# A change to a kernel

A Trainium2 kernel in raw Bass. Each change is traced through the code before it is run; then its result is given, and at the end why.

## The inputs

From the reference program:

~~~python
D_MODEL = 1024
BATCH = 1
SEQ = 1024
DEPTH = 1
DEC_BATCH = 1
DEC_SEQ = 64
PAST_LEN = 128
CHUNK = 64
N_MEM = 256
N_BRANCHES = 3
A_HEADS = 6
A_KV_HEADS = 2
HEAD_DIM = 128
ROT_DIM = HEAD_DIM // 4
IDX_HEADS = 8
IDX_DIM = 64
IDX_ROT_DIM = IDX_DIM // 4
TOPK_MAX = 256
Q_BLOCK = 128
B_HEADS = 6
B_KEY_DIM = 128
B_VAL_DIM = 128
C_HEADS = 4
C_HEAD_DIM = 128
A_WIDTH = A_HEADS * HEAD_DIM
B_WIDTH = B_HEADS * B_VAL_DIM
C_WIDTH = C_HEADS * C_HEAD_DIM
D_FF = 4 * D_MODEL
ROPE_THETA = 500000.0
EPS = 1e-6
IN_WIDTHS = (
    A_HEADS * HEAD_DIM,
    A_KV_HEADS * HEAD_DIM,
    A_KV_HEADS * HEAD_DIM,
    IDX_HEADS * IDX_DIM,
    IDX_DIM,
    IDX_HEADS,
    B_HEADS * B_KEY_DIM,
    B_HEADS * B_KEY_DIM,
    B_HEADS * B_VAL_DIM,
    B_HEADS * B_VAL_DIM,
    C_WIDTH,
    N_BRANCHES * D_MODEL,
)
IN_WIDTH = sum(IN_WIDTHS)
kernel_name = "dsa_hgrn2_memory_gated_streaming_encoder_step"
_drawn_inputs = setup_inputs
def setup_inputs(seed: int = 0) -> dict:
    key = jax.random.key(seed)
    ks = jax.random.split(key, 24)
    def nrm(k, shape, scale=1.0):
        return jax.random.normal(k, shape, jnp.float32) * scale
    def gain(k, shape):
        return 1.0 + 0.05 * jax.random.normal(k, shape, jnp.float32)
    return {
        'x_prompt': nrm(ks[0], (BATCH, SEQ, D_MODEL)),
        'x_sample': nrm(ks[1], (DEC_BATCH, DEC_SEQ, D_MODEL)),
        'cache_k': nrm(ks[2], (DEPTH, DEC_BATCH, PAST_LEN, A_KV_HEADS, HEAD_DIM)),
        'cache_v': nrm(ks[3], (DEPTH, DEC_BATCH, PAST_LEN, A_KV_HEADS, HEAD_DIM)),
        'cache_idx_k': nrm(ks[4], (DEPTH, DEC_BATCH, PAST_LEN, IDX_DIM)),
        'state_hgrn': nrm(ks[5], (DEPTH, DEC_BATCH, B_HEADS, B_KEY_DIM, B_VAL_DIM)),
        'cache_mem_k': nrm(ks[6], (DEPTH, DEC_BATCH, N_MEM, C_HEADS, C_HEAD_DIM)),
        'cache_mem_v': nrm(ks[7], (DEPTH, DEC_BATCH, N_MEM, C_HEADS, C_HEAD_DIM)),
        'mem_prompt': nrm(ks[8], (BATCH, N_MEM, D_MODEL)),
        'w_in': nrm(ks[9], (DEPTH, D_MODEL, IN_WIDTH), D_MODEL ** -0.5),
        'w_mem_kv': nrm(ks[10], (DEPTH, D_MODEL, 2 * C_WIDTH), D_MODEL ** -0.5),
        'mem_norm_gain': gain(ks[11], (DEPTH, D_MODEL)),
        'hgrn_lb_logits': nrm(ks[12], (DEPTH + 1, B_HEADS * B_KEY_DIM), 0.5),
        'hgrn_norm_gain': gain(ks[13], (DEPTH, B_HEADS, B_VAL_DIM)),
        'w_out_a': nrm(ks[14], (DEPTH, A_WIDTH, D_MODEL), A_WIDTH ** -0.5),
        'w_out_b': nrm(ks[15], (DEPTH, B_WIDTH, D_MODEL), B_WIDTH ** -0.5),
        'w_out_c': nrm(ks[16], (DEPTH, C_WIDTH, D_MODEL), C_WIDTH ** -0.5),
        'w_out': nrm(ks[17], (DEPTH, D_MODEL, D_MODEL), D_MODEL ** -0.5),
        'pre_mix_gain': gain(ks[18], (DEPTH, D_MODEL)),
        'post_mix_gain': gain(ks[19], (DEPTH, D_MODEL)),
        'pre_ffn_gain': gain(ks[20], (DEPTH, D_MODEL)),
        'post_ffn_gain': gain(ks[21], (DEPTH, D_MODEL)),
        'w_up': nrm(ks[22], (DEPTH, D_MODEL, D_FF), D_MODEL ** -0.5),
        'w_down': nrm(ks[23], (DEPTH, D_FF, D_MODEL), D_FF ** -0.5),
    }
def setup_inputs(seed=0):
    import zlib
    import numpy as np
    out = dict(_drawn_inputs(seed))
    spreads = {}
    factors = {}
    for name, (base, spread) in spreads.items():
        noise = np.random.default_rng([zlib.crc32(name.encode()), seed]).standard_normal(out[name].shape)
        drawn = base * np.exp(spread * noise) if base else spread * noise
        out[name] = __import__('jax').numpy.asarray(drawn.astype(out[name].dtype))
    for name, factor in factors.items():
        out[name] = (out[name] * factor).astype(out[name].dtype)
    return out
~~~

## The kernel

This version passes the check below. Parts that the changes do not touch are left out, as marked.

~~~python
from contextlib import ExitStack
import numpy as np
import concourse.bass as bass
from concourse import mybir
P = 128
D_MODEL, SEQ, DEC, PAST, N_MEM = 1024, 1024, 64, 128, 256
HD, IDX_D = 128, 64
A_HEADS, A_KV, IDX_HEADS, B_HEADS, C_HEADS = 6, 2, 8, 6, 4
GROUP = A_HEADS // A_KV
A_W, KV_W, IDX_W = A_HEADS * HD, A_KV * HD, IDX_HEADS * IDX_D
B_W, C_W = B_HEADS * HD, C_HEADS * HD
D_FF = 4 * D_MODEL
EPS, NEG, MASKED = 1e-6, -3.0e38, 1.0e30
TOPK_P, TOPK_S = min(256, SEQ // 4), min(256, (PAST + DEC) // 4)
T_ALL = SEQ + DEC
T_PAD = -(-T_ALL // P) * P
N_TILE = T_PAD // P
TILE_P = SEQ // P
KT = D_MODEL // P
GROUPS = [(0, 384), (384, 384), (768, T_ALL - 768)]
# ... lines 21 to 25 left out
OFF_V = OFF_K + KV_W
OFF_IQ = OFF_V + KV_W
OFF_IK = OFF_IQ + IDX_W
# ... lines 29 to 35 left out
IDX_KW = IDX_D + IDX_HEADS
F32, F32R, I32 = mybir.dt.float32, mybir.dt.float32r, mybir.dt.int32
ALU, ACT, AX = mybir.AluOpType, mybir.ActivationFunctionType, mybir.AxisListType
LEVELS = [1, 2, 4, 8, 16, 32, 64]
OFF_COS, OFF_SIN = 0, 16
OFF_ICOS, OFF_ISIN = 32, 40
ROPE_W = 48
class Shared:
    pass
class IndexBuffers:
    pass
# ... lines 47 to 55 stand in the diff
    return (i + 1) * P if i < TILE_P else PAST + DEC
BIAS_OFF = [sum(n_keys(j) for j in range(i)) for i in range(N_TILE + 1)]
def bcast(ap, n):
    return ap.unsqueeze(2).to_broadcast([ap.shape[0], ap.shape[1], n])
def bcast_mid(ap, n):
    return ap.unsqueeze(1).to_broadcast([ap.shape[0], n, ap.shape[1]])
def build(nc, io):
    with ExitStack() as ctx:
        g = Shared()
        g.nc, g.io = nc, io
        g.sb = lambda name, shape, dt=F32: ctx.enter_context(nc.sbuf_tensor(name, shape, dt))
        g.sem = lambda name: ctx.enter_context(nc.semaphore(name))
        g.ps = ctx.enter_context(nc.psum_tensor("ps", [P, 8, 512], F32))
        dram = lambda name, shape: nc.dram_tensor(name, shape, F32, kind="Internal").ap()
        g.d_q = dram("d_q", (T_ALL, A_W))
        g.d_iq = dram("d_iq", (T_ALL, IDX_W))
        g.d_ik = dram("d_ik", (T_ALL, IDX_KW))
# ... lines 73 to 78 left out
        g.d_gate = dram("d_gate", (3 * D_MODEL, T_ALL))
        g.d_y = dram("d_y", (A_W + B_W + C_W, T_ALL))
        g.d_x2 = dram("d_x2", (T_ALL, D_MODEL))
        g.ident = g.sb("ident", [P, P])
        g.gains = g.sb("gains", [P, 3, KT])
        ring_semaphores(g)
        with ExitStack() as mid:
            g.bias = mid.enter_context(nc.sbuf_tensor("bias", [P, BIAS_OFF[N_TILE]], F32))
            with ExitStack() as first:
                weight_ring(g, first, "w1")
                g.h_hi = first.enter_context(nc.sbuf_tensor("h_hi", [P, KT, T_PAD], F32R))
                g.h_lo = first.enter_context(nc.sbuf_tensor("h_lo", [P, KT, T_PAD], F32R))
# ... lines 91 to 109 left out
    sb = lambda name, dt: ctx.enter_context(g.nc.sbuf_tensor(f"{tag}_{name}", [P, 2, SLAB], dt))
    g.w_raw, g.w_hi, g.w_lo = sb("raw", F32), sb("hi", F32R), sb("lo", F32R)
# ... lines 112 to 118 left out
def load_slab(g, sp, n, src, k):
    if n >= 2:
        sp.wait_ge(g.w_split, n - 1)
    cols = src.shape[2]
    dst = g.w_raw[:, n % 2, 0:k * cols].rearrange("p (k c) -> p k c", k=k)
    sp.dma_start(dst, src).then_inc(g.w_loaded[n % 2], 16)
def round_slab(g, act, n, size):
    s = n % 2
    act.wait_ge(g.w_loaded[s], 16 * (n // 2 + 1))
    if n >= 2:
        act.wait_ge(g.w_used, n - 1)
    g.nc.scalar.activation(g.w_hi[:, s, 0:size], g.w_raw[:, s, 0:size], ACT.Copy).then_inc(g.w_rounded, 1)
# ... lines 131 to 144 left out
def w_cols(w, c0, n):
    return w[:, c0:c0 + n].rearrange("(k p) c -> p k c", p=P)
def block_norm(g, ahead):
    nc, io = g.nc, g.io
    NT = N_TILE + N_MEM // P
    with ExitStack() as ctx:
        xs = ctx.enter_context(nc.sbuf_tensor("n_x", [P, NT, D_MODEL], F32))
        junk = ctx.enter_context(nc.sbuf_tensor("n_junk", [P, D_MODEL], F32))
        ss = ctx.enter_context(nc.sbuf_tensor("n_ss", [P, NT], F32))
        rs = ctx.enter_context(nc.sbuf_tensor("n_rs", [P, NT], F32))
        x_in = g.arrived
        c_in, zeroed, squared, mean, root = (g.sem("n_const"), g.sem("n_zero"), g.sem("n_sq"),
                                             g.sem("n_mean"), g.sem("n_root"))
        scaled, turned, hi_done, lo_done = g.sem("n_scaled"), g.sem("n_turned"), g.sem("n_hi"), g.sem("n_lo")
        srcs = [io["x_prompt"][0, i * P:(i + 1) * P, :] for i in range(TILE_P)] + [io["x_sample"][0]]
        srcs += [io["mem_prompt"][0, i * P:(i + 1) * P, :] for i in range(N_MEM // P)]
        units = []
# ... lines 162 to 165 left out
        with nc.Block() as block:
# ... lines 167 to 180 left out
            def _(act):
# ... lines 182 to 192 left out
                for u, (k, which, tiles, c0, n) in enumerate(units):
# ... lines 194 to 197 left out
                    nc.scalar.activation(dst, g.ps[:, u % 8, 0:n], ACT.Copy,
                                         scale=g.gains[:, which, k:k + 1]).then_inc(hi_done, 1)
            @block.vector
            def _(dve):
# ... lines 202 to 213 left out
                for u, (k, which, tiles, c0, n) in enumerate(units):
                    dve.wait_ge(hi_done, u + 1)
                    hi = (g.h_hi, g.m_hi)[which][:, k, c0:c0 + n]
                    lo = (g.h_lo, g.m_lo)[which][:, k, c0:c0 + n]
                    nc.vector.scalar_tensor_tensor(out=lo, in0=g.ps[:, u % 8, 0:n],
                                                   scalar=g.gains[:, which, k:k + 1], in1=hi.bitcast(F32),
                                                   op0=ALU.mult, op1=ALU.subtract).then_inc(lo_done, 1)
            @block.tensor
            def _(pe):
                pe.wait_ge(c_in, 64)
                pe.wait_ge(scaled, NT)
                for u, (k, which, tiles, c0, n) in enumerate(units):
                    if u >= 8:
                        pe.wait_ge(lo_done, u - 7)
# ... lines 228 to 231 left out
                    last.then_inc(turned, 1)
def token_units(dests):
    return [(i, rows(i), dests(i)) for i in range(N_TILE)]
def row_slice(i):
    return slice(i * P, i * P + rows(i))
def feature_units(d, f0):
    return [(ft, c0, n, d[f0 + ft * P:f0 + (ft + 1) * P, c0:c0 + n]) for ft in range(2) for c0, n in GROUPS]
def kv_dest(io, prompt, sample, i):
    return io[prompt][0, 0, i * P:(i + 1) * P] if i < TILE_P else io[sample][0, 0]
# ... lines 241 to 260 stand in the diff
    w = io["w_in"][0]
    rope = (2, HD, 16, OFF_COS, OFF_SIN)
    def flat(name_p, name_s, i):
        return kv_dest(io, name_p, name_s, i).rearrange("t h d -> t (h d)")
    plan.append(SlabPlan("t", w_cols(w, OFF_K, 256), 256,
                          token_units(lambda i: [(flat("new_k_prompt", "new_k_sample", i), 0, 256)]),
# ... lines 267 to 269 left out
    def to_rows(d, off, n, func, rope=None):
        for j in range(n):
            plan.append(SlabPlan("t", w_cols(w, off + j * 256, 256), 256,
                                  token_units(lambda i: [(d[row_slice(i), j * 256:(j + 1) * 256], 0, 256)]),
                                  func, rope=rope))
# ... lines 275 to 277 left out
    to_rows(g.d_q, OFF_Q, 3, ACT.Copy, rope=rope)
# ... lines 279 to 287 left out
def block_project(g, tag, plan, with_index, ahead):
    nc, io = g.nc, g.io
    n0 = g.slab
    g.slab += len(plan)
    NB, NS = 4, 8
    coming = plan + ahead
    order = []
    for s, sl in enumerate(plan):
# ... lines 296 to 305 left out
    with ExitStack() as ctx:
# ... lines 307 to 309 left out
        cs_in, full, staged = g.sem(f"{tag}_cs_in"), g.sem(f"{tag}_full"), g.sem(f"{tag}_staged")
# ... lines 311 to 315 left out
        with nc.Block() as block:
            @block.sync
            def _(sp):
                sp.dma_start(cs[:], io["c_rope"]).then_inc(cs_in, 16)
                if ix:
                    sp.dma_start(fg.lgt[:], io["hgrn_lb_logits"].rearrange("r (h p) -> p r h", p=P),
# ... lines 322 to 327 stand in the diff
                            ft, c0, w, h = u
                            sp.wait_ge(fg.summed, n - decays[0] + 1)
                            for dst, src in ((g.d_kk, fg.kk), (g.d_cum, fg.cum)):
# ... lines 331 to 336 left out
                            sp.wait_ge(staged, n + 1)
                        if sl.kind == "t":
                            for dst, c0, c in u[2]:
# ... lines 340 to 347 stand in the diff
            def _(pool):
                pool.wait_ge(cs_in, 16)
                parts = 0
                for s, sl in enumerate(plan):
                    if s + 1 < len(coming):
# ... lines 353 to 355 left out
                    heads, width, half, co, so = sl.rope
                    for n in range(first[s], first[s + 1]):
                        i, r, _ = order[n][1]
                        x = stage[0:r, n % NS, 0:heads * width].rearrange("p (h d) -> p h d", h=heads)
                        x1, x2 = x[:, :, 0:half], x[:, :, half:2 * half]
# ... lines 361 to 364 left out
                        if parts:
                            pool.wait_ge(rope_done, parts)
                        for j, (a, b) in enumerate(((x1, cos), (x2, sin), (x2, cos), (x1, sin))):
                            last = nc.gpsimd.tensor_tensor(t[j], a, b, ALU.mult)
                        parts += 1
                        last.then_inc(rope_part, 1)
                        pool.wait_ge(rope_part, parts)
                        nc.gpsimd.tensor_tensor(x1, t[0], t[1], ALU.subtract)
                        nc.gpsimd.tensor_tensor(x2, t[2], t[3], ALU.add).then_inc(rope_done, 1)
            @block.scalar
            def _(act):
# ... lines 376 to 378 left out
                for s, sl in enumerate(plan):
                    for n in range(first[s], first[s + 1]):
                        u = order[n][1]
                        if n == first[s] + (1 if s else 0) and s + 1 < len(coming):
                            round_slab(g, act, n0 + s + 1, KT * coming[s + 1].cols)
# ... lines 384 to 390 stand in the diff
                        for n in range(first[s], first[s + 1]):
                            x = stage[:, n % NS, 0:order[n][1][2]]
                            act.wait_ge(fg.made, n - decays[0] + 1)
# ... lines 394 to 397 left out
            def _(pe):
                for s, sl in enumerate(plan):
                    w = slab_view(g, n0 + s, KT, sl.cols)
                    x = (g.m_hi, g.m_lo) if sl.mem else (g.h_hi, g.h_lo)
                    pe.wait_ge(g.w_split, n0 + s + 1)
                    for n in range(first[s], first[s + 1]):
                        u = order[n][1]
                        if n >= NB:
                            pe.wait_ge(staged, n - NB + 1)
# ... lines 407 to 414 left out
                        last.then_inc(full, 1)
# ... lines 416 to 420 left out
            if ix:
                @block.vector
                def _(dve):
                    forget_bounds(g, fg, dve)
                    index_select(g, ix, dve)
                    for s, sl in enumerate(plan):
                        if sl.kind != "decay":
                            continue
                        for n in range(first[s], first[s + 1]):
                            ft, c0, w, h = order[n][1]
# ... lines 431 to 446 left out
    sb = lambda name, shape: ctx.enter_context(g.nc.sbuf_tensor("fg_" + name, shape, F32))
# ... lines 448 to 457 left out
    V = g.nc.vector
# ... lines 459 to 463 left out
        last = V.tensor_tensor(fg.lgt[:, r, :], fg.lgt[:, r, :], fg.lmx[:], ALU.subtract)
# ... lines 465 to 479 left out
    sb = lambda name, shape: ctx.enter_context(nc.sbuf_tensor(name, shape, F32))
# ... lines 481 to 488 left out
    ix.in_, ix.turned, ix.kept, ix.scored = g.sem("ix_in"), g.sem("ix_turned"), g.sem("ix_kept"), g.sem("ix_scored")
# ... lines 490 to 493 left out
    ix.units = [(i, h, c, min(512, n_keys(i) - c)) for i in SCORED
                for c in range(0, n_keys(i), 512) for h in range(IDX_HEADS)]
    ix.turns = [("q", i) for i in range(N_TILE)] + [("k", j) for j in range(len(ix.k_tiles))]
# ... lines 497 to 500 left out
        sp.dma_start(dst, src, allow_slow_non_contiguous=True).then_inc(ix.in_, 16)
# ... lines 502 to 512 left out
    for n, (kind, j) in enumerate(ix.turns):
        bank = g.ps[:, 4 + n % IX_BANKS, :]
# ... lines 515 to 533 left out
        half = slice((h % 2) * IDX_D, (h % 2) * IDX_D + IDX_D)
        k0 = (0 if i < TILE_P else SEQ) + c
# ... lines 536 to 548 left out
    for n, (kind, j) in enumerate(ix.turns):
        bank = g.ps[:, 4 + n % IX_BANKS, :]
# ... lines 551 to 591 left out
        link(v.tensor_scalar(left, sc, bar, 0.0, ALU.is_gt, ALU.add, accum_out=cnt))
# ... lines 593 to 601 left out
YB0, YC0 = A_W, A_W + B_W
# ... lines 603 to 609 left out
def block_branches(g):
    nc, io = g.nc, g.io
    V, S, G = nc.vector, nc.scalar, nc.gpsimd
    with ExitStack() as ctx:
        sb = lambda name, shape, dt=F32: ctx.enter_context(nc.sbuf_tensor("br_" + name, shape, dt))
# ... lines 615 to 638 left out
        ms, expo = sb("ms", [P, B_HEADS]), sb("expo", [P, B_HEADS])
# ... lines 640 to 642 left out
        sem = lambda name: g.sem("br_" + name)
        k_set, mk_set, s_set, s_step = sem("k_set"), sem("mk_set"), sem("set"), sem("step")
        s_in = [sem("in0"), sem("in1")]
        t_done, t_kept = sem("t_done"), sem("t_kept")
# ... lines 647 to 686 left out
        with nc.Block() as block:
# ... lines 688 to 1040 left out
            def _(dve):
# ... lines 1042 to 1126 left out
                for n in range(N_SLOT):
# ... lines 1128 to 1145 left out
                    if slot == 1 and i < N_TILE:
                        r = rows(i)
                        for pair in range(2):
# ... lines 1149 to 1152 left out
                            V.tensor_scalar(ctop[0:r, hs], ctop[0:r, hs], -SCALE, None, ALU.mult).then_inc(c_top, 1)
# ... lines 1154 to 1159 left out
                    if slot == 2 and i < N_TILE:
# ... lines 1161 to 1163 left out
                        V.tensor_tensor(cp[0:r], cp[0:r], bcast(cden[0:r, :], N_MEM), ALU.mult).then_inc(c_norm, 1)
# ... lines 1165 to 1168 left out
                    if slot == 0 and i >= 1:
                        t = rows(i - 1)
                        dve.wait_ge(sq_done, i)
                        V.tensor_reduce(ms[0:t, :], sq[0:t, :].rearrange("p (h d) -> p h d", h=B_HEADS),
                                        AX.X, ALU.add).then_inc(ms_done, 1)
                    for pos in steps_now[1:]:
                        recur_keep(i, pos)
                    if slot == 2 and i >= 1:
                        t = rows(i - 1)
                        if i >= 2:
                            dve.wait_ge(yb_out, 16 * (i - 1))
# ... lines 1180 to 1239 stand in the diff
                    split_slab(g, pool, n0 + s, BRANCHES[b][2] * 256)
                split_slab(g, pool, n0 + len(slabs), SLAB)
# ... lines 1242 to 1272 stand in the diff
                        pe.wait_ge(gated, u - NB + 1)
                    w, y = slab_view(g, n0 + s, kt, 256), (y_hi, y_lo)
                    fs, cs = slice((f % 2) * P, (f % 2 + 1) * P), slice(c0, c0 + n)
                    three_products(pe, g.ps[:, u % NB, 0:n], lambda a, k: w[a][:, k, fs],
                                   lambda a, k: y[a][:, b % 2, k, cs], kt).then_inc(full, 1)
                    if u % 6 == 5:
                        pe.drain().then_inc(g.w_used, 1)
# ... lines 1280 to 1294 stand in the diff
                    if b == 0:
                        nc.vector.tensor_tensor(dst, ps, gt, ALU.mult).then_inc(gated, 1)
                    else:
                        if u > per_branch:
                            dve.wait_ge(summed, u - per_branch)
# ... lines 1300 to 1308 stand in the diff
    load_slab(g, sp, n, w_cols(g.io["w_out"][0], s * 256, 256), KT)
def load_up(g, sp, s, n):
    load_slab(g, sp, n, w_cols(g.io["w_up"][0], s * 256, 256), KT)
def block_out(g):
    nc, io = g.nc, g.io
    n0 = g.slab
    NSL = D_MODEL // 256
    g.slab += NSL
# ... lines 1317 to 1396 stand in the diff
                        pe.wait_ge(g.w_split, n0 + s + 1)
                    if u >= NB:
                        pe.wait_ge(kept, u - NB + 1)
                    w, c = slab_view(g, n0 + s, KT, 256), slice(i * P, (i + 1) * P)
                    three_products(pe, g.ps[:, u % NB, 0:256], lambda a, k: x[a][:, k, c],
# ... lines 1402 to 1420 stand in the diff
                    dve.wait_ge(hi_done, k + 1)
# ... lines 1422 to 1454 stand in the diff
    nc, io = g.nc, g.io
    n0 = g.slab
    N_GRP = D_FF // FF_G
    g.slab += 4 * N_GRP
    assert n0 % 2 == 0
# ... lines 1460 to 1466 left out
    with ExitStack() as ctx:
        sb = lambda name, shape, dt=F32: ctx.enter_context(nc.sbuf_tensor("ff_" + name, shape, dt))
        u_hi, u_lo = sb("u_hi", [P, FK, T_PAD], F32R), sb("u_lo", [P, FK, T_PAD], F32R)
        relu, sq = sb("relu", [P, 2, 384]), sb("sq", [P, 2, 384])
        sem = lambda name: g.sem("ff_" + name)
        (up_full, up_free, squared, sq_made, u_ready, dn_full, acc_done, group_done, zeroed) = (sem(n) for n in (
# ... lines 1473 to 1500 left out
                def split(n, slot):
                    pool.wait_ge(g.w_rounded, n + 1)
                    G.tensor_tensor(g.w_lo[:, slot, :], g.w_raw[:, slot, :], g.w_hi[:, slot, :].bitcast(F32),
                                    ALU.subtract).then_inc(g.w_split, 1)
# ... lines 1505 to 1586 left out
    nc, io = g.nc, g.io
    acc = g.big[:].rearrange("p (i c) -> p i c", c=D_MODEL)
    with ExitStack() as ctx:
        sb = lambda name, shape: ctx.enter_context(nc.sbuf_tensor("fin_" + name, shape, F32))
        gain, junk, x2, ss = sb("gain", [P, D_MODEL]), sb("junk", [P, D_MODEL]), sb("x2", [P, N_TILE, D_MODEL]), sb("ss", [P, N_TILE])
        sem = lambda name: g.sem("fin_" + name)
        gain_in, x_in = sem("gain_in"), g.arrived
        sq, v, r_, q, n_, done, out, zeroed = (sem(n) for n in ("sq", "v", "r", "q", "n", "done", "out", "zeroed"))
# ... lines 1595 to 1645 left out
    rope = np.zeros((N_TILE * P, ROPE_W), np.float32)
    for half, c, s in ((HD // 8, OFF_COS, OFF_SIN), (IDX_D // 8, OFF_ICOS, OFF_ISIN)):
# ... lines 1648 to 1666 left out
    io = {n[3:]: nc.dram_tensor(n, a.shape, _mybir.dt.from_np(a.dtype), kind="ExternalInput").ap()
          for n, a in arrays.items()}
    for name, shape in _OUTS:
        io[name] = nc.dram_tensor(f"out_{name}", shape, _mybir.dt.float32, kind="ExternalOutput").ap()
# ... lines 1671 to 1673 left out
~~~

## The check

Each version is built for the chip and then run in the instruction-level simulator with its race detector on. The run must end, and the outputs must be finite and agree with the reference within bounds. A version can fail by a data race, a semaphore race, a deadlock, NaN or inf, wrong values, a read of memory that it has not written, or a refusal by the build. The simulator fills memory that was never written with NaN and refuses most reads of bytes that still belong to an earlier tile.

## Change 1, to the kernel above

~~~diff
--- before.py
+++ after.py
@@ -47,9 +47,10 @@
 class ForgetBuffers:
     pass
 class SlabPlan:
-    def __init__(self, kind, w, cols, units, func, rope=None, mem=False):
+    def __init__(self, kind, w, cols, units, func, rope=None, mem=False, kept=None):
         self.kind, self.w, self.cols, self.units = kind, w, cols, units
         self.func, self.rope, self.mem = func, rope, mem
+        self.kept = kept or cols
 def rows(i):
     return P if i < TILE_P else DEC
 def n_keys(i):
@@ -241,20 +242,23 @@
 def plan_first(g):
     io, plan = g.io, []
     w = io["w_in"][0]
-    for j in range(2):
-        plan.append(SlabPlan("t", w_cols(w, OFF_IQ + j * 256, 256), 256,
-                              token_units(lambda i: [(g.d_iq[row_slice(i), j * 256:(j + 1) * 256], 0, 256)]),
-                              ACT.Copy, rope=(4, IDX_D, 8, OFF_ICOS, OFF_ISIN)))
-    plan.append(SlabPlan("t", w_cols(w, OFF_IK, IDX_KW), IDX_KW,
-                          token_units(lambda i: [(g.d_ik[row_slice(i), :], 0, IDX_KW),
-                                                 (kv_dest(io, "new_idx_k_prompt", "new_idx_k_sample", i), 0, IDX_D)]),
-                          ACT.Copy, rope=(1, IDX_D, 8, OFF_ICOS, OFF_ISIN)))
-    for j in range(4):
+    def memory(j):
         out = io["new_mem_k_prompt"] if j < 2 else io["new_mem_v_prompt"]
         out = out[0, 0].rearrange("n h d -> n (h d)")
         c0 = (j % 2) * 256
         units = [(i, P, [(out[i * P:(i + 1) * P, c0:c0 + 256], 0, 256)]) for i in range(N_MEM // P)]
         plan.append(SlabPlan("t", w_cols(io["w_mem_kv"][0], j * 256, 256), 256, units, ACT.Copy, mem=True))
+    for j in range(2):
+        plan.append(SlabPlan("t", w_cols(w, OFF_IQ + j * 256, 256), 256,
+                              token_units(lambda i: [(g.d_iq[row_slice(i), j * 256:(j + 1) * 256], 0, 256)]),
+                              ACT.Copy, rope=(4, IDX_D, 8, OFF_ICOS, OFF_ISIN)))
+        memory(j)
+    plan.append(SlabPlan("t", w_cols(w, OFF_IK, 256), 256,
+                          token_units(lambda i: [(g.d_ik[row_slice(i), :], 0, IDX_KW),
+                                                 (kv_dest(io, "new_idx_k_prompt", "new_idx_k_sample", i), 0, IDX_D)]),
+                          ACT.Copy, rope=(1, IDX_D, 8, OFF_ICOS, OFF_ISIN), kept=IDX_KW))
+    memory(2)
+    memory(3)
     return plan
 def plan_second(g):
     io, plan = g.io, []
@@ -322,6 +326,8 @@
                                  allow_slow_non_contiguous=True).then_inc(fg.set_, 16)
                     index_loads(g, ix, sp)
                 for s, sl in enumerate(plan):
+                    if s + 2 < len(coming):
+                        load_slab(g, sp, n0 + s + 2, coming[s + 2].w, KT)
                     for n in range(first[s], first[s + 1]):
                         u = order[n][1]
                         if sl.kind == "decay":
@@ -340,8 +346,6 @@
                                 sp.dma_start(dst, stage[0:u[1], n % NS, c0:c0 + c]).then_inc(stored[n % NS], 16)
                         else:
                             sp.dma_start(u[3], stage[:, n % NS, 0:u[2]]).then_inc(stored[n % NS], 16)
-                    if s + 2 < len(coming):
-                        load_slab(g, sp, n0 + s + 2, coming[s + 2].w, KT)
                 for j in range(NS):
                     sp.wait_ge(stored[j], 16 * per[j])
             @block.gpsimd
@@ -384,7 +388,7 @@
                         act.wait_ge(full, n + 1)
                         if n >= NS:
                             act.wait_ge(stored[n % NS], 16 * n_out[n - NS])
-                        r, c = (u[1], sl.cols) if sl.kind == "t" else (P, u[2])
+                        r, c = (u[1], sl.kept) if sl.kind == "t" else (P, u[2])
                         nc.scalar.activation(stage[0:r, n % NS, 0:c], g.ps[0:r, n % NB, 0:c],
                                              sl.func).then_inc(staged, 1)
                     if sl.kind == "decay":
@@ -1180,60 +1184,71 @@
                         for _ in range(2):
                             bank, h0 = half_unit()
                             V.tensor_copy(ybT[:, h0:h0 + H3, 0:t], bank[:, :, 0:t]).then_inc(hp_free, 1)
-BRANCHES = [("w_out_a", 0, A_HEADS), ("w_out_b", YB0, B_HEADS), ("w_out_c", YC0, C_HEADS)]
+BRANCHES = [("w_out_c", YC0, C_HEADS, 2), ("w_out_a", 0, A_HEADS, 0), ("w_out_b", YB0, B_HEADS, 1)]
 def block_gate_merge(g):
     nc, io = g.nc, g.io
     n0 = g.slab
     slabs = [(b, j) for b in range(3) for j in range(D_MODEL // 256)]
     g.slab += len(slabs)
-    units = [(s, b, 2 * j + ft, c0, n) for s, (b, j) in enumerate(slabs) for ft in range(2) for c0, n in GROUPS]
+    units = [(s, b, 2 * j + ft, c0, n) for s, (b, j) in enumerate(slabs) for c0, n in GROUPS for ft in range(2)]
     per_branch = len(units) // 3
-    pieces = [(b, k) for b in range(3) for k in range(BRANCHES[b][2])]
+    pieces = [(b, half * (BRANCHES[b][2] // 2), c0, n) for b in range(3) for c0, n in GROUPS for half in range(2)]
+    per_pieces = len(pieces) // 3
     NB, NG = 4, 4
+    early = {0: (0, 4), 2: (4, 6)}
     with ExitStack() as ctx:
         sb = lambda name, shape, dt=F32: ctx.enter_context(nc.sbuf_tensor("gm_" + name, shape, dt))
         y_hi, y_lo = sb("y_hi", [P, 2, A_HEADS, T_ALL], F32R), sb("y_lo", [P, 2, A_HEADS, T_ALL], F32R)
-        y_raw, gate, tmp = sb("y_raw", [P, 2, T_ALL]), sb("gate", [P, NG, 384]), sb("tmp", [P, 384])
+        y_raw, gate, tmp = sb("y_raw", [P, 2, A_HEADS // 2 * 384]), sb("gate", [P, NG, 384]), sb("tmp", [P, 384])
         sem = lambda name: g.sem("gm_" + name)
         y_in, hi_done, lo_done = [sem("y_in0"), sem("y_in1")], sem("hi"), sem("lo")
         gate_in = [sem(f"gate_in{j}") for j in range(NG)]
         full, gated, summed = sem("full"), sem("gated"), sem("summed")
+        def piece(m):
+            b, k0, c0, n = pieces[m]
+            nk = BRANCHES[b][2] // 2
+            raw = y_raw[:, m % 2, 0:nk * n].rearrange("p (k t) -> p k t", k=nk)
+            return raw, y_hi[:, b % 2, k0:k0 + nk, c0:c0 + n], y_lo[:, b % 2, k0:k0 + nk, c0:c0 + n]
+        def after(u):
+            b = u // per_branch
+            return per_pieces * (b + 1) + u % per_branch // 4 if u % 4 == 3 and b < 2 else None
         with nc.Block() as block:
             @block.sync
             def _(sp):
                 def load_piece(m):
-                    b, k = pieces[m]
+                    b, k0, c0, n = pieces[m]
+                    nk, row = BRANCHES[b][2] // 2, BRANCHES[b][1] + k0 * P
                     if m >= 2:
                         sp.wait_ge(lo_done, m - 1)
-                    sp.dma_start(y_raw[:, m % 2, :], g.d_y[BRANCHES[b][1] + k * P:BRANCHES[b][1] + (k + 1) * P, :]
+                    sp.dma_start(piece(m)[0], g.d_y[row:row + nk * P, c0:c0 + n].rearrange("(k p) t -> p k t", p=P)
                                  ).then_inc(y_in[m % 2], 16)
                 def load_weights(s):
                     b, j = slabs[s]
                     load_slab(g, sp, n0 + s, w_cols(io[BRANCHES[b][0]][0], j * 256, 256), BRANCHES[b][2])
+                def load_gate(u):
+                    s, b, f, c0, n = units[u]
+                    if u >= NG:
+                        sp.wait_ge(gated, u - NG + 1)
+                    row = BRANCHES[b][3] * D_MODEL + f * P
+                    sp.dma_start(gate[:, u % NG, 0:n], g.d_gate[row:row + P, c0:c0 + n]).then_inc(gate_in[u % NG], 16)
                 load_weights(0)
+                load_piece(0)
+                load_piece(1)
+                load_gate(0)
+                load_gate(1)
+                load_piece(2)
                 load_weights(1)
-                m = 0
-                for b in range(3):
-                    while m < len(pieces) and pieces[m][0] <= min(b + 1, 2) and (b > 0 or pieces[m][0] == 0):
-                        load_piece(m)
-                        m += 1
-                        if b == 0:
-                            continue
-                        break
-                    for u in range(b * per_branch, (b + 1) * per_branch):
-                        s, _, f, c0, n = units[u]
-                        if u >= NG:
-                            sp.wait_ge(gated, u - NG + 1)
-                        row = b * D_MODEL + f * P
-                        sp.dma_start(gate[:, u % NG, 0:n], g.d_gate[row:row + P, c0:c0 + n]).then_inc(gate_in[u % NG], 16)
-                        if u % 4 == 3 and m < len(pieces) and pieces[m][0] == b + 1:
-                            load_piece(m)
-                            m += 1
-                        if u % 6 == 5 and s + 2 < len(slabs):
-                            load_weights(s + 2)
-                        elif u % 6 == 5:
-                            load_out(g, sp, s + 2 - len(slabs), n0 + s + 2)
-                assert m == len(pieces)
+                for m in range(3, per_pieces):
+                    load_piece(m)
+                for u in range(2, len(units)):
+                    load_gate(u)
+                    if after(u) is not None:
+                        load_piece(after(u))
+                    s = u // 6
+                    if u % 6 == 2 and s + 2 < len(slabs):
+                        load_weights(s + 2)
+                    elif u % 6 == 2:
+                        load_out(g, sp, s + 2 - len(slabs), n0 + s + 2)
             @block.gpsimd
             def _(pool):
                 for s, (b, j) in enumerate(slabs):
@@ -1242,31 +1257,30 @@
             @block.scalar
             def _(act):
                 def split(m):
-                    b, k = pieces[m]
+                    raw, hi, _ = piece(m)
                     act.wait_ge(y_in[m % 2], 16 * (m // 2 + 1))
-                    if b == 2:
-                        act.wait_ge(full, per_branch)
-                    nc.scalar.activation(y_hi[:, b % 2, k, :], y_raw[:, m % 2, :], ACT.Copy).then_inc(hi_done, 1)
+                    nc.scalar.activation(hi, raw, ACT.Copy).then_inc(hi_done, 1)
                 round_slab(g, act, n0, BRANCHES[0][2] * 256)
-                m = 0
-                while pieces[m][0] == 0:
+                for m in range(per_pieces):
                     split(m)
-                    m += 1
-                round_slab(g, act, n0 + 1, BRANCHES[0][2] * 256)
+                    if m == 2:
+                        round_slab(g, act, n0 + 1, BRANCHES[0][2] * 256)
                 for u, (s, b, f, c0, n) in enumerate(units):
                     if u % 6 == 1 and u > 6:
+                        act.wait_ge(full, u)
                         size = BRANCHES[slabs[s + 1][0]][2] * 256 if s + 1 < len(slabs) else SLAB
                         round_slab(g, act, n0 + s + 1, size)
-                    if u % 4 == 3 and m < len(pieces) and pieces[m][0] == b + 1:
+                    if after(u) is not None:
                         act.wait_ge(full, u + 1)
-                        split(m)
-                        m += 1
+                        split(after(u))
             @block.tensor
             def _(pe):
                 for u, (s, b, f, c0, n) in enumerate(units):
                     kt = BRANCHES[b][2]
-                    if u % per_branch == 0:
-                        pe.wait_ge(lo_done, sum(BRANCHES[q][2] for q in range(b + 1)))
+                    if b == 0:
+                        pe.wait_ge(lo_done, min(per_pieces, u % 6 // 2 * 2 + 2) if u < 6 else per_pieces)
+                    elif u % per_branch == 0:
+                        pe.wait_ge(lo_done, (b + 1) * per_pieces)
                     if u % 6 == 0:
                         pe.wait_ge(g.w_split, n0 + s + 1)
                     if u >= NB:
@@ -1280,15 +1294,12 @@
             @block.vector
             def _(dve):
                 def split(m):
-                    b, k = pieces[m]
+                    raw, hi, lo = piece(m)
                     dve.wait_ge(hi_done, m + 1)
-                    nc.vector.tensor_tensor(y_lo[:, b % 2, k, :], y_raw[:, m % 2, :],
-                                            y_hi[:, b % 2, k, :].bitcast(F32), ALU.subtract).then_inc(lo_done, 1)
-                m = 0
-                while pieces[m][0] == 0:
-                    split(m)
-                    m += 1
+                    nc.vector.tensor_tensor(lo, raw, hi.bitcast(F32), ALU.subtract).then_inc(lo_done, 1)
                 for u, (s, b, f, c0, n) in enumerate(units):
+                    for m in range(*early.get(u, (0, 0))):
+                        split(m)
                     dve.wait_ge(full, u + 1)
                     dve.wait_ge(gate_in[u % NG], 16 * (u // NG + 1))
                     dst, ps, gt = g.merged[:, f, c0:c0 + n], g.ps[:, u % NB, 0:n], gate[:, u % NG, 0:n]
@@ -1300,9 +1311,8 @@
                         nc.vector.tensor_tensor(tmp[:, 0:n], ps, gt, ALU.mult).then_inc(gated, 1)
                         dve.wait_ge(gated, u + 1)
                         nc.vector.tensor_tensor(dst, dst, tmp[:, 0:n], ALU.add).then_inc(summed, 1)
-                    if u % 4 == 3 and m < len(pieces) and pieces[m][0] == b + 1:
-                        split(m)
-                        m += 1
+                    if after(u) is not None:
+                        split(after(u))
 def token_srcs(io):
     return [io["x_prompt"][0, i * P:(i + 1) * P, :] for i in range(TILE_P)] + [io["x_sample"][0]]
 def load_out(g, sp, s, n):
@@ -1317,80 +1327,106 @@
     NB = 4
     units = [(s, i) for s in range(NSL) for i in range(N_TILE)]
     spare = lambda k: g.big[:, k * D_MODEL:(k + 1) * D_MODEL]
-    gain, junk, xin, x2 = spare(0), spare(1), [spare(2), spare(3)], [spare(4), spare(5)]
+    NX = 3
+    xin, x2, junk, junk2 = [spare(j) for j in range(NX)], [spare(NX + j) for j in range(NX)], spare(6), spare(7)
+    turns = [(gr, k) for gr in range(len(GROUPS)) for k in range(KT)]
+    turn_after = {5: [0], N_TILE - 1: [1, 2]}
     with ExitStack() as ctx:
         sb = lambda name, shape: ctx.enter_context(nc.sbuf_tensor("out_" + name, shape, F32))
-        o_all = sb("o_all", [P, N_TILE, D_MODEL])
-        ss, s2 = sb("ss", [P, N_TILE]), sb("s2", [P, N_TILE])
+        o_all, gain = sb("o_all", [P, N_TILE, D_MODEL]), sb("gain", [P, D_MODEL])
+        parts, ss, s2, expo = sb("parts", [P, N_TILE, NSL]), sb("ss", [P, N_TILE]), sb("s2", [P, N_TILE]), sb("expo", [P, 1])
         sem = lambda name: g.sem("out_" + name)
-        hi_done, lo_done, full, kept = sem("hi"), sem("lo"), sem("full"), sem("kept")
-        gain_in, x_in, x2_out = sem("gain_in"), [sem("x_in0"), sem("x_in1")], [sem("x2_out0"), sem("x2_out1")]
-        sq1, v1, r1, q1, n1, x2_done, sq2, v2, r2, q2, n2 = (sem(n) for n in (
-            "sq1", "v1", "r1", "q1", "n1", "x2_done", "sq2", "v2", "r2", "q2", "n2"))
+        hi_done, lo_done, full, kept, squared = sem("hi"), sem("lo"), sem("full"), sem("kept"), sem("squared")
+        gain_in, x_in, x2_out = sem("gain_in"), [sem(f"x_in{j}") for j in range(NX)], [sem(f"x2_out{j}") for j in range(NX)]
+        sum1, r1, x2_done, sq2, r2, n2 = (sem(n) for n in ("sum1", "r1", "x2_done", "sq2", "r2", "n2"))
         t_done, t_hi, t_lo, zeroed = sem("t_done"), sem("t_hi"), sem("t_lo"), sem("zeroed")
         srcs = token_srcs(io)
-        turns = [(k, c0, n) for k in range(KT) for c0, n in GROUPS]
+        def group_turns(i):
+            return [v for v, (gr, _) in enumerate(turns) if gr in turn_after.get(i, [])]
+        def turned(v):
+            gr, k = turns[v]
+            c0, n = GROUPS[gr]
+            return k, c0, n, g.ps[:, 4 + v % 4, 0:n]
         with nc.Block() as block:
             def store(sp, i):
                 sp.wait_ge(x2_done, i + 1)
-                sp.dma_start(g.d_x2[row_slice(i), :], x2[i % 2][0:rows(i), :]).then_inc(x2_out[i % 2], 16)
+                sp.dma_start(g.d_x2[row_slice(i), :], x2[i % NX][0:rows(i), :]).then_inc(x2_out[i % NX], 16)
             @block.sync
             def _(sp):
+                sp.dma_start(gain[:], io["post_mix_gain"][0].partition_broadcast(P)).then_inc(gain_in, 16)
                 for s in range(2, NSL):
                     load_out(g, sp, s, n0 + s)
                 sp.wait_ge(lo_done, KT)
-                sp.dma_start(gain, io["post_mix_gain"][0].partition_broadcast(P)).then_inc(gain_in, 16)
                 for i in range(N_TILE):
                     r = rows(i)
-                    if i == 2:
+                    if i == NX:
                         for s in range(2):
                             load_up(g, sp, s, n0 + NSL + s)
-                    if i >= 2:
-                        sp.wait_ge(x2_done, i - 1)
-                    sp.dma_start(xin[i % 2][0:r, :], srcs[i]).then_inc(x_in[i % 2], 16)
-                    if i >= 1:
-                        store(sp, i - 1)
-                store(sp, N_TILE - 1)
-                sp.wait_ge(x2_out[0], 16 * ((N_TILE + 1) // 2))
-                sp.wait_ge(x2_out[1], 16 * (N_TILE // 2))
+                    if i >= NX:
+                        store(sp, i - NX)
+                    sp.dma_start(xin[i % NX][0:r, :], srcs[i]).then_inc(x_in[i % NX], 16)
+                for i in range(N_TILE - NX, N_TILE):
+                    store(sp, i)
+                for j in range(NX):
+                    sp.wait_ge(x2_out[j], 16 * len(range(j, N_TILE, NX)))
             @block.gpsimd
             def _(pool):
+                G = nc.gpsimd
+                G.memset(expo[:], -0.5).then_inc(zeroed, 1)
+                pool.wait_ge(zeroed, 3)
                 for s in range(1, NSL + 1):
                     split_slab(g, pool, n0 + s, SLAB)
+                def inverse_root(v, counter, done):
+                    G.tensor_scalar(v, v, 1.0 / D_MODEL, EPS, ALU.mult, ALU.add).then_inc(counter, 1)
+                    pool.wait_ge(counter, 2 * done + 1)
+                    G.tensor_tensor(v, v, expo[0:v.shape[0], :], ALU.pow).then_inc(counter, 1)
+                for j in range(N_TILE + 1):
+                    if j < N_TILE:
+                        pool.wait_ge(sum1, j + 1)
+                        inverse_root(ss[0:rows(j), j:j + 1], r1, j)
+                    if j >= 1:
+                        i, r = j - 1, rows(j - 1)
+                        pool.wait_ge(sq2, i + 1)
+                        inverse_root(s2[0:r, i:i + 1], r2, i)
+                        pool.wait_ge(r2, 2 * i + 2)
+                        G.tensor_scalar(o_all[0:r, i, :], x2[i % NX][0:r, :], s2[0:r, i:i + 1], None,
+                                        ALU.mult).then_inc(n2, 1)
             @block.scalar
             def _(act):
+                def second_square(i):
+                    r = rows(i)
+                    act.wait_ge(x2_done, i + 1)
+                    if i:
+                        act.wait_ge(sq2, i)
+                    nc.scalar.activation(junk2[0:r, :], x2[i % NX][0:r, :], ACT.Square,
+                                         accum_out=s2[0:r, i:i + 1]).then_inc(sq2, 1)
                 for k in range(KT):
                     nc.scalar.activation(g.h_hi[:, k, 0:T_ALL], g.merged[:, k, :], ACT.Copy).then_inc(hi_done, 1)
+                act.wait_ge(lo_done, KT)
                 for u, (s, i) in enumerate(units):
+                    r = rows(i)
                     if i == (1 if s else 0):
                         round_slab(g, act, n0 + s + 1, SLAB)
                     act.wait_ge(full, u + 1)
-                    nc.scalar.activation(o_all[0:rows(i), i, s * 256:(s + 1) * 256], g.ps[0:rows(i), u % NB, 0:256],
-                                         ACT.Copy).then_inc(kept, 1)
-                    if s == NSL - 1:
-                        r = rows(i)
-                        if i == 0:
-                            act.wait_ge(lo_done, KT)
-                        act.wait_ge(kept, u + 1)
-                        if i:
-                            act.wait_ge(sq2, i)
-                        nc.scalar.activation(junk[0:r, :], o_all[0:r, i, :], ACT.Square,
-                                             accum_out=ss[0:r, i:i + 1]).then_inc(sq1, 1)
-                        act.wait_ge(v1, i + 1)
-                        nc.scalar.activation(ss[0:r, i:i + 1], ss[0:r, i:i + 1], ACT.Sqrt).then_inc(r1, 1)
-                        act.wait_ge(x2_done, i + 1)
-                        nc.scalar.activation(junk[0:r, :], x2[i % 2][0:r, :], ACT.Square,
-                                             accum_out=s2[0:r, i:i + 1]).then_inc(sq2, 1)
-                        act.wait_ge(v2, i + 1)
-                        nc.scalar.activation(s2[0:r, i:i + 1], s2[0:r, i:i + 1], ACT.Sqrt).then_inc(r2, 1)
-                for u, (k, c0, n) in enumerate(turns):
-                    act.wait_ge(t_done, u + 1)
-                    nc.scalar.activation(g.h_hi[:, k, c0:c0 + n], g.ps[:, u % 8, 0:n], ACT.Copy,
-                                         scale=g.gains[:, 2, k:k + 1]).then_inc(t_hi, 1)
+                    if u >= 4:
+                        act.wait_ge(squared, u - 3)
+                    nc.scalar.activation(junk[0:r, u % 4 * 256:(u % 4 + 1) * 256], g.ps[0:r, u % NB, 0:256], ACT.Square,
+                                         accum_out=parts[0:r, i, s:s + 1]).then_inc(squared, 1)
+                    if s < NSL - 1:
+                        continue
+                    if i >= 1:
+                        second_square(i - 1)
+                    if i == N_TILE - 1:
+                        second_square(i)
+                    for v in group_turns(i):
+                        k, c0, n, bank = turned(v)
+                        act.wait_ge(t_done, v + 1)
+                        nc.scalar.activation(g.h_hi[:, k, c0:c0 + n], bank, ACT.Copy,
+                                             scale=g.gains[:, 2, k:k + 1]).then_inc(t_hi, 1)
             @block.tensor
             def _(pe):
                 pe.wait_ge(lo_done, KT)
-                pe.wait_ge(zeroed, 2)
+                pe.wait_ge(zeroed, 3)
                 x = (g.h_hi, g.h_lo)
                 for u, (s, i) in enumerate(units):
                     if i == 0:
@@ -1402,19 +1438,31 @@
                                    lambda b, k: w[b][:, k, :], KT).then_inc(full, 1)
                     if i == N_TILE - 1:
                         pe.drain().then_inc(g.w_used, 1)
-                pe.wait_ge(n2, N_TILE)
-                for u, (k, c0, n) in enumerate(turns):
-                    if u >= 8:
-                        pe.wait_ge(t_lo, u - 7)
-                    for j in range(-(-n // P)):
-                        i = c0 // P + j
-                        r = rows(i)
-                        last = pe.transpose(g.ps[:, u % 8, j * P:j * P + r], o_all[0:r, i, k * P:(k + 1) * P],
-                                            g.ident[0:r, 0:r])
-                    last.then_inc(t_done, 1)
+                    if s < NSL - 1:
+                        continue
+                    for v in group_turns(i):
+                        k, c0, n, bank = turned(v)
+                        if k == 0:
+                            pe.wait_ge(n2, -(-(c0 + n) // P))
+                        if v >= 4:
+                            pe.wait_ge(t_lo, v - 3)
+                        for j in range(-(-n // P)):
+                            q = c0 // P + j
+                            last = pe.transpose(bank[:, j * P:j * P + rows(q)], o_all[0:rows(q), q, k * P:(k + 1) * P],
+                                                g.ident[0:rows(q), 0:rows(q)])
+                        last.then_inc(t_done, 1)
             @block.vector
             def _(dve):
                 V = nc.vector
+                def new_x(i):
+                    r = rows(i)
+                    dve.wait_ge(r1, 2 * i + 2)
+                    dve.wait_ge(x_in[i % NX], 16 * (i // NX + 1))
+                    if i >= NX:
+                        dve.wait_ge(x2_out[i % NX], 16 * (i // NX))
+                        dve.wait_ge(n2, i - NX + 1)
+                    V.scalar_tensor_tensor(out=x2[i % NX][0:r, :], in0=o_all[0:r, i, :], scalar=ss[0:r, i:i + 1],
+                                           in1=xin[i % NX][0:r, :], op0=ALU.mult, op1=ALU.add).then_inc(x2_done, 1)
                 for t in (g.h_hi, g.h_lo):
                     V.memset(t[:, :, T_ALL:T_PAD].bitcast(F32), 0.0).then_inc(zeroed, 1)
                 for k in range(KT):
@@ -1422,33 +1470,23 @@
                     V.tensor_tensor(g.h_lo[:, k, 0:T_ALL], g.merged[:, k, :], g.h_hi[:, k, 0:T_ALL].bitcast(F32),
                                     ALU.subtract).then_inc(lo_done, 1)
                 dve.wait_ge(gain_in, 16)
-                for i in range(N_TILE):
-                    r = rows(i)
-                    o, a, b = o_all[0:r, i, :], ss[0:r, i:i + 1], s2[0:r, i:i + 1]
-                    x_new = x2[i % 2][0:r, :]
-                    dve.wait_ge(sq1, i + 1)
-                    V.tensor_scalar(a, a, 1.0 / D_MODEL, EPS, ALU.mult, ALU.add).then_inc(v1, 1)
-                    dve.wait_ge(r1, i + 1)
-                    V.reciprocal(a, a).then_inc(q1, 1)
-                    dve.wait_ge(q1, i + 1)
-                    V.scalar_tensor_tensor(out=o, in0=o, scalar=a, in1=gain[0:r, :],
-                                           op0=ALU.mult, op1=ALU.mult).then_inc(n1, 1)
-                    dve.wait_ge(n1, i + 1)
-                    dve.wait_ge(x_in[i % 2], 16 * (i // 2 + 1))
-                    if i >= 2:
-                        dve.wait_ge(x2_out[i % 2], 16 * (i // 2))
-                    V.tensor_tensor(x_new, o, xin[i % 2][0:r, :], ALU.add).then_inc(x2_done, 1)
-                    dve.wait_ge(sq2, i + 1)
-                    V.tensor_scalar(b, b, 1.0 / D_MODEL, EPS, ALU.mult, ALU.add).then_inc(v2, 1)
-                    dve.wait_ge(r2, i + 1)
-                    V.reciprocal(b, b).then_inc(q2, 1)
-                    dve.wait_ge(q2, i + 1)
-                    V.tensor_scalar(o, x_new, b, None, ALU.mult).then_inc(n2, 1)
-                for u, (k, c0, n) in enumerate(turns):
-                    dve.wait_ge(t_hi, u + 1)
-                    V.scalar_tensor_tensor(out=g.h_lo[:, k, c0:c0 + n], in0=g.ps[:, u % 8, 0:n],
-                                           scalar=g.gains[:, 2, k:k + 1], in1=g.h_hi[:, k, c0:c0 + n].bitcast(F32),
-                                           op0=ALU.mult, op1=ALU.subtract).then_inc(t_lo, 1)
+                for u, (s, i) in enumerate(units):
+                    r, c = rows(i), slice(s * 256, (s + 1) * 256)
+                    dve.wait_ge(squared, u + 1)
+                    V.tensor_tensor(o_all[0:r, i, c], g.ps[0:r, u % NB, 0:256], gain[0:r, c], ALU.mult).then_inc(kept, 1)
+                    if s < NSL - 1:
+                        continue
+                    V.tensor_reduce(ss[0:r, i:i + 1], parts[0:r, i, :], AX.X, ALU.add).then_inc(sum1, 1)
+                    if i >= 1:
+                        new_x(i - 1)
+                    if i == N_TILE - 1:
+                        new_x(i)
+                    for v in group_turns(i):
+                        k, c0, n, bank = turned(v)
+                        dve.wait_ge(t_hi, v + 1)
+                        V.scalar_tensor_tensor(out=g.h_lo[:, k, c0:c0 + n], in0=bank, scalar=g.gains[:, 2, k:k + 1],
+                                               in1=g.h_hi[:, k, c0:c0 + n].bitcast(F32),
+                                               op0=ALU.mult, op1=ALU.subtract).then_inc(t_lo, 1)
 FF_G = 512
 FK = FF_G // P
 def block_ffn(g):
~~~

### Trace

1. Hunks in order.
 - `SlabPlan` gains `kept`, defaulting to `cols`.
 - `plan_first`: the memory slabs are interleaved with the index slabs. The IK slab is 256 wide with `kept=IDX_KW`.
 - `block_project`, sync: `load_slab(n0+s+2)` moves ahead of the stores of slab s.
 - `block_project`, scalar: staging copies `sl.kept` columns.
 - `block_gate_merge`: branch order C, A, B with a gate index; units run group-major; 18 pieces over `y_raw` [P,2,1152]; new waits on `full`, `hi_done`, `lo_done`; weights load at `u % 6 == 2`.
 - `block_out`: `gain`, `parts` and `expo` are new; `xin` and `x2` have three slots; matmuls use banks 0-3 and transposes banks 4-7; roots move to gpsimd with `pow`; sums come from PSUM squares; transposes start after tile 5.

2. `plan_first`. The slab count stays 7 (it was 2+1+4), so `g.slab` and `assert n0 % 2 == 0` keep their parity. Columns OFF_IK to OFF_IK+255 exist in `w_in`, whose later sections are wide. The PE writes 256 columns of a bank, staging keeps 72, and the stores read 72 and 64. Rope's view `x` spans 1*64, of which it reads `x1` and `x2`. All read bytes are written. The store's wait on `rope_done` is in lines left out. `rope_done` rises only in rope slabs, and `parts` counts only those, so interleaving matches if the unseen line counts likewise.

3. Moved load. For s, `sp.wait_ge(g.w_split, n - 1)` with n = n0+s+2 asks for the split of slab s. Can sync block there with stores pending? Stores of s-1 are already issued. Slab s is rounded by scalar at unit `first[s-1]+1` and split by gpsimd in its pass s-1. A memory slab has 2 units, so unit first+1 exists. The round's `w_used` wait needs only slab s-2. No cycle. The raw slot being overwritten held slab s, and its split follows its rounding. Closed.

4. Gate merge, start. Sync: weights 0, pieces 0 and 1, gates 0 and 1, piece 2 (`lo_done`>=1), weights 1, piece 3 (>=2), piece 4 (>=3), piece 5 (>=4). Scalar splits 0, 1, 2, rounds slab 1, then splits 3, 4, 5. Vector, `early`: 0-3 before u=0 and 4-5 before u=2. PE waits `lo_done` 2, 4, 6 at u=0, 2, 4. Piece 5's load needs piece 3's lo, made before u=0. Vector's u=0 and u=1 need `full` 1 and 2, which need only `lo_done` 2. No cycle.

5. Middle and end. `after(3)`=6, `after(7)`=7, `after(23)`=11, `after(27)`=12, `after(47)`=17. Piece 12 lands in y slot 0, read by branch 0. The old `full, per_branch` wait is gone; does anything replace it? `act.wait_ge(full, u + 1)` asks for 28, above the 24 of branch 0. Vector's lo write follows `hi_done` 13. Closed. PE at u=24 waits 12 and at u=48 waits 18; pieces 11 and 17 are split after vector's units 23 and 47, which PE has already completed.

6. Weights. At u=2 sync loads slab 2 after slab 0's split. Scalar at u=7 waits `full` 7, then rounds slab 2 with `w_used` covering slab 0. PE unit 6 needs slab 1, rounded in the prologue. At u=62 and 68 the two `load_out` calls fill n0+12 and n0+13, and scalar rounds n0+12 at u=67. Closed.

7. Merge data. Gate rows use index 2, 0, 1 for C, A, B, matching the weights and `YC0`, 0, `YB0`. Unit u and u-24 share f and c0, so `dst` accumulates correctly, and `gated, u + 1` covers the branch-0 write. C pieces have nk=2 and k0 0 and 2; A and B have nk=3 and k0 0 and 3. The DMA maps (k p) on the DRAM side; SBUF partitions stay in dim 0, as the Trainium skill's DMA page demands.

8. Space in merge. y 104448, `y_raw` 9216, gate 6144, tmp 1536, ring 49152 (SLAB = 2048), `big` 36864 if `merged` views it, ident 512, gains 96: 207968 of about 212992. Growth is 512 bytes. The margin is 5024 less unseen small buffers. In `block_out`: 36864+73728+49152+36864+4096+220+608 = 201532. It fits.

9. `block_out`, aliasing. 36864+73728+49152+36864 leaves no room for a separate `merged`, so it must overlap `big`; do new writers clobber it? `xin` loads follow `sp.wait_ge(lo_done, KT)`; the junks follow `act.wait_ge(lo_done, KT)`; x2 is written after `squared`, hence later. `gain` has its own buffer, so loading it first is safe. spare(7) ends at column 8192 of 9216.

10. PSUM. Scalar squares bank u%4, vector reads it after `squared, u + 1`, and PE reuses it after `kept, u-3`. Thus scalar and vector are never in one bank together. Transposes: bank 4+v%4, `t_done`, `t_hi`, `t_lo`, reuse at `t_lo, v - 3`. The PSUM page's bank x quadrant rule holds.

11. Can gpsimd's splits block the roots? It must split n0+4 first. That slab is loaded by sync at i=3, where the earlier passes had no wait, after splits of n0+2 and n0+3. Scalar rounds n0+4 at s=3, i=1, before `second_square(0)`. Then r1 reaches 2, `new_x(0)` runs, x2_done becomes 1 and scalar resumes. No cycle.

12. Chain at i=8. Vector: reduce gives sum1=9; `new_x(7)` waits r1>=16, x_in[1]>=48, x2_out[1]>=32, n2>=5; `new_x(8)` waits r1>=18. Gpsimd at j=8 forms root 8 before waiting sq2>=8, which scalar supplies after x2_done 8. Sync at i=7 stores tile 4, then loads xin 7. The final waits are 48 each: three tiles per slot. Slot reuse is ordered by the store's semaphore and `n2`.

13. Does `new_x` read `o_all` still in flight from the same engine? The Trainium skill warns that DRAIN alone is no fence. Here r1 depends on sum1, raised by a reduce issued after the last `o_all` write on the strict FIFO engine, so the wait is a real fence. The in-place root waits `2 * done + 1`, and the scaling waits `2 * i + 2`.

14. Early transposes. At i=5, PE waits n2>=3; tile 2 needs sum1>=4 and sq2>=3, both from i=3 work. Scalar overwrites `h_hi` columns 0-383 while PE still reads tiles 6-8, columns 768 up. s=3 is the last slab, and `t_done` follows the matmuls of tiles 0-2. Groups 1 and 2 wait n2 6 and 9 after i=8, and scalar and vector do both last tiles before those turns.

15. Values and legality. x2 = (o*gain)*rs + x equals the old form; the squares are of the ungained o. `parts` is written at all four s before the reduce. `zeroed` is awaited at its total, 3, from two engines. Gpsimd touches only SBUF. `pow` on gpsimd with a tensor exponent: the Trainium skill does not say, and the kernel's own `expo` buffer in `block_branches` suggests such a use, though its line is left out.

16. No fault follows from the printed lines. The riskiest access is the overwrite of `h_hi` during the last slab, closed by `act.wait_ge(t_done, v + 1)`. Residual doubt lies in `pow` on gpsimd, the merge block's space and the unseen rope count. The forecast is a pass.

Verdict before the run: it passes the check (chance of passing: 84 in 100).

### Result

The version passed the check.

## Why change 1 passed

A near version failed with a data race:

~~~text
PsumBankConflict: PSUM bank conflict (core 0): Activation READ(ps) and the earlier DVE READ(ps) both use PSUM bank 0, partitions 0-31, and nothing orders them: the earlier instruction is DVE instruction #1614 and engine Activation is only synchronized with DVE instructions through #1613.
Prior Instruction I-19159 : DVE TensorTensor wait:S[out_full]>=1 out=[dt.float32@out_o_all_set:[[9216, 128], [1, 256]]] in=[dt.float32@ps_set:[[4096, 128], [1, 256]], dt.float32@out_gain_set:[[1024, 128], [1, 256]]] op=AluOpType.mult  update:S[out_kept]++1
[cut]
~~~

From that version to this one:

~~~diff
--- before.py
+++ after.py
@@ -1434,5 +1434,4 @@
                     if u >= NB:
                         pe.wait_ge(kept, u - NB + 1)
-                        pe.wait_ge(squared, u - NB + 1)
                     w, c = slab_view(g, n0 + s, KT, 256), slice(i * P, (i + 1) * P)
                     three_products(pe, g.ps[:, u % NB, 0:256], lambda a, k: x[a][:, k, c],
@@ -1474,9 +1473,8 @@
                 for u, (s, i) in enumerate(units):
                     r, c = rows(i), slice(s * 256, (s + 1) * 256)
-                    dve.wait_ge(full, u + 1)
+                    dve.wait_ge(squared, u + 1)
                     V.tensor_tensor(o_all[0:r, i, c], g.ps[0:r, u % NB, 0:256], gain[0:r, c], ALU.mult).then_inc(kept, 1)
                     if s < NSL - 1:
                         continue
-                    dve.wait_ge(squared, u + 1)
                     V.tensor_reduce(ss[0:r, i:i + 1], parts[0:r, i, :], AX.X, ALU.add).then_inc(sum1, 1)
                     if i >= 1:
~~~

The easiest place to break is the PSUM bank that scalar and vector both read in `block_out`. Scalar runs `ACT.Square` on `g.ps[0:r, u % NB, 0:256]`, and vector multiplies the same bank by `gain`. In the near version both engines waited only for the matmul: the message shows the DVE TensorTensor with `wait:S[out_full]>=1`, reading `ps` into `out_o_all`, and an Activation read of PSUM bank 0 with nothing ordering the two.

Here vector waits with `dve.wait_ge(squared, u + 1)`, which the square itself raises. Its read starts only after scalar's read of that bank has finished. In the other direction, PE refills the bank only after `pe.wait_ge(kept, u - NB + 1)`, and scalar's next square there waits for that matmul. Because `kept` now implies `squared`, PE's separate wait on `squared` could go, and so could vector's second one before the reduce.

The deciding rule is in both the message and the Trainium skill's PSUM page: two different engines may not access one bank in the same 32-partition quadrant at once, reads against reads included. The page reports the scalar-read and vector-read pair raising `PSUM_COLLISION` on every measured execute. This kernel on a chip: not run.

The trace in hindsight. The forecast was right. Step 10 decided it: it found scalar squaring first, vector reading after `squared, u + 1`, and PE reusing the bank after `kept`. Step 16 nevertheless named the `h_hi` overwrite as the riskiest access.

Step 11 is false where it says slab n0+4 is loaded "after splits of n0+2 and n0+3". `sp.wait_ge(g.w_split, n - 1)` then asks for n0+3, which covers splits through n0+2 only; the load of n0+5 needs n0+3. The absence of a cycle stands. Step 1 wrongly lists `hi_done` among the merge block's new waits: `dve.wait_ge(hi_done, m + 1)` is an unchanged line. Step 3's rounding point `first[s-1]+1` does not hold for slab 1, which `first[s] + (1 if s else 0)` rounds at `first[0]`; its conclusion is unaffected.

Step 2 left the store's wait on `rope_done` to unseen lines, step 8 counted the space on the assumption that `merged` views `big`, and step 15 guessed about `pow` on gpsimd. The pass settles that the build and simulator accept the unseen wait, the space and `pow`; it does not show where `merged` lies.

To carry over. When a change makes a second engine read a matmul's PSUM bank directly, check that one reader waits on the other's completion and not only on the matmul's, and that PE's refill wait covers both readers.
